# A change to a kernel

A Trainium2 kernel in raw Bass. Each change is traced through the code before it is run; then its result is given, and at the end why.

## The inputs

From the reference program:

~~~python
D_MODEL = 1024
BATCH = 1
SEQ = 512
DEPTH = 2
DEC_BATCH = 8
DEC_SEQ = 1
PAST_LEN = 2048
PAGE_SIZE = 128
N_MIXERS = 2
N_GMLP = (DEPTH + 1) // 2
N_ATT = DEPTH // 2
CHUNK = 128
GMLP_WIDTH = 2 * D_MODEL
GMLP_GROUPS = 8
GMLP_GROUP_DIM = GMLP_WIDTH // GMLP_GROUPS
N_HEADS = 16
HEAD_DIM = D_MODEL // N_HEADS
N_KV_HEADS = 4
GROUP = N_HEADS // N_KV_HEADS
IDX_HEADS = 8
IDX_DIM = 64
TOPK_MAX = 256
Q_BLOCK = 128
ROPE_THETA = 10000.0
IDX_SCALE = (IDX_DIM ** -0.5) * (IDX_HEADS ** -0.5)
ATT_SIZES = (N_HEADS * HEAD_DIM, N_KV_HEADS * HEAD_DIM, N_KV_HEADS * HEAD_DIM,
             IDX_HEADS * IDX_DIM, IDX_DIM, IDX_HEADS)
ATT_PROJ = sum(ATT_SIZES)
PEER_HEADS = 8
N_KEYS = 128
N_EXPERTS = N_KEYS * N_KEYS
PEER_TOPK = 16
PEER_KEY_DIM = 256
PEER_HALF = PEER_KEY_DIM // 2
PEER_BLOCK = 128
EPS = 1e-6
kernel_name = "gmlp_dsa_peer_hybrid_step"
~~~

The reference program's inputs, by name, type and shape:

~~~text
x_prompt: float32 [1, 512, 1024]
x_sample: float32 [8, 1, 1024]
cache_k: float32 [1, 160, 128, 4, 64]
cache_v: float32 [1, 160, 128, 4, 64]
cache_idx_k: float32 [1, 160, 128, 64]
page_table: int32 [8, 16]
norm_mix_g: float32 [2, 1024]
norm_ffn_g: float32 [2, 1024]
gmlp_w_in: float32 [1, 1024, 4096]
gmlp_v_g: float32 [1, 2048]
gmlp_w_s: float32 [1, 8, 128, 128]
gmlp_b_s: float32 [1, 8, 128]
gmlp_w_out: float32 [1, 2048, 1024]
att_w_in: float32 [1, 1024, 2120]
att_q_norm_g: float32 [1, 64]
att_k_norm_g: float32 [1, 64]
att_idx_k_norm_g: float32 [1, 64]
att_w_out: float32 [1, 1024, 1024]
peer_w_q: float32 [2, 1024, 2048]
peer_sub_k1: float32 [2, 128, 128]
peer_sub_k2: float32 [2, 128, 128]
peer_u: float32 [2, 16384, 1024]
peer_v: float32 [2, 16384, 1024]
~~~

## The kernel

This version passes the check below. Parts that the changes do not touch are left out, as marked.

~~~python
import math
from contextlib import ExitStack
import numpy as np
import concourse.bass as bass
from concourse import mybir
F32 = mybir.dt.float32
F32R = mybir.dt.float32r
BF16 = mybir.dt.bfloat16
U32 = mybir.dt.uint32
I32 = mybir.dt.int32
ALU = mybir.AluOpType
ACT = mybir.ActivationFunctionType
AX = mybir.AxisListType.X
P = 128
D = 1024
KC = D // P
TP, TS = 512, 8
T = TP + TS
HT = T // 2
NB = 5
BLOCK = [(b * P, P) for b in range(4)] + [(TP, TS)]
# ... lines 22 to 25 left out
NHEAD, NKV, HD, IH = 16, 4, 64, 8
PH, NK, TOPK = 8, 128, 16
# ... lines 28 to 36 stand in the diff
          ("att", 20), ("ao", 8), ("q1", HTN), ("s1", NK), ("y1", NK)]
BASE = {}
# ... lines 39 to 43 left out
DVE_TILES = {}
_t = 0
for _name, _n in PHASES:
    DVE_TILES[_name] = _t
    _t += {"w_out": 8, "s0": 0, "s1": 0}.get(_name, _n)
MIX_AFTER = [[]] * 4 + [[0], [1], [2], [3], [4], [5], [6, 7], [8], [9, 10], [11, 12], [13], [14, 15]]
ACT_TILES = {"s0": 0, "s1": NK}
class Count:
    def __init__(self):
        self.at = 0
    def up(self, by=1):
        self.at = self.at + by
        return by
# ... lines 57 to 73 left out
def build(nc, a, outs, layers=2):
# ... lines 75 to 77 left out
    with es:
        def sem(name):
            return es.enter_context(nc.semaphore(name))
        START = 16512
        def at(name, shape, dt, offset):
            assert offset + int(np.prod(shape[1:])) * mybir.dt.size(dt) <= 212800, (name, offset)
            return nc.alloc_sbuf_tensor_at(name, shape, dt, offset=START + offset)
        place = [0]
        def sb(name, shape, dt=F32):
            t = at(name, shape, dt, place[0])
            place[0] += (int(np.prod(shape[1:])) * mybir.dt.size(dt) + 31) // 32 * 32
            return t
        x = sb("x", [P, KC, T])
        h_at = place[0]
        h_hi = sb("h_hi", [P, KC, T], F32R)
        h_lo = sb("h_lo", [P, KC, T], F32R)
        g_hi = at("g_hi", [P, VT, T], F32R, h_at)
        raw = [sb(f"raw{r}", [P, KC, P]) for r in range(4)]
        w_hi = [sb(f"w_hi{r}", [P, KC, P], F32R) for r in range(2)]
        w_lo = [sb(f"w_lo{r}", [P, KC, P], F32R) for r in range(2)]
        ident = sb("ident", [P, P])
        ones = sb("ones", [P, P])
# ... lines 100 to 106 stand in the diff
        def region(start=None):
            p = [top if start is None else start]
            def take(name, shape, dt=F32):
                t = at(name, shape, dt, p[0])
                p[0] += (int(np.prod(shape[1:])) * mybir.dt.size(dt) + 31) // 32 * 32
                take.end = p[0]
                return t
            take.end = p[0]
            return take
        take = region()
# ... lines 117 to 131 left out
        vrstd = take("vrstd", [P, NB])
        mixb = take("mixb", [P, 2, T])
        wcaus = take("wcaus", [P, P])
# ... lines 135 to 141 stand in the diff
        work = take("work", [P, HTN, P])
        cand = at("cand", [P, PH, TOPK, TOPK], F32, sc_at)
        cwork = at("cwork", [P, PH, TOPK * TOPK], F32, work_at)
        hot = at("hot", [P, PH, TOPK, TOPK], F32, work_at)
        keyv = take("keyv", [P, HTN, TOPK])
        keyi = take("keyi", [P, HTN, TOPK], U32)
        keyf = take("keyf", [P, HTN, TOPK])
        topv = take("topv", [P, PH, TOPK])
        topd = take("topd", [P, PH, TOPK])
        topp = take("topp", [P, PH, TOPK], U32)
        row = take("row", [P, 2, PH, TOPK], U32)
# ... lines 153 to 175 stand in the diff
        qi_at = take.end
        qiT = take("qiT", [P, 4, T])
# ... lines 178 to 208 left out
        take = region(max(after_tiles, again_take.end))
# ... lines 210 to 242 left out
        passed = h_take("passed", [P, SK], BF16)
        tied = at("tied", [P, SK], F32, h_at)
# ... lines 245 to 251 stand in the diff
        acc_free_dve, acc_free_act = sem("acc_free_dve"), sem("acc_free_act")
        loaded, x_loaded = sem("loaded"), sem("x_loaded")
# ... lines 254 to 263 left out
        dve_step, act_step = sem("dve_step"), sem("act_step")
        gate_exp_in, gate_exp_done = sem("gate_exp_in"), sem("gate_exp_done")
        route_done, routeT_done = sem("route_done"), sem("routeT_done")
        slotT_done, hot_done, gate_mm = sem("slotT_done"), sem("hot_done"), sem("gate_mm")
        gate_taken = sem("gate_taken")
        gate_stored = [sem(f"gate_stored{r}") for r in range(2)]
# ... lines 270 to 276 stand in the diff
        rms_h_done, rope_done = sem("rms_h_done"), sem("rope_done")
        qM_ready, sel_ready = sem("qM_ready"), sem("sel_ready")
# ... lines 279 to 295 left out
        dest = {"ki": lambda j: kiT[:], "wi": lambda j: wiT[:], "qi": lambda j: qiT[:, j, :],
                "k": lambda j: kT2[:, j, :], "v": lambda j: vA[:, j, :], "q": lambda j: qA[:, j, :]}
# ... lines 298 to 304 stand in the diff
            def load(n, r):
                sp.dma_start(raw[r][:], a["slabs"][n].rearrange("p (c m) -> p c m", c=KC)).then_inc(
# ... lines 307 to 310 left out
            def next_load(q, r):
                sp.wait_ge(hi_done, q * 4 + (r - 3))
                sp.wait_ge(lo_done, q * 4 + (r - 3))
                load(q * 4 + r, r)
            def loads(first, last):
                with sp.Fori(first // 4, last // 4, 1) as q:
                    for r in range(4):
# ... lines 318 to 324 stand in the diff
                    n = q * 4 + r
                    sp.wait_ge(acc_free_act, n + (l * NK + 3))
                    sp.dma_start(act_d[l][n], gelu[:, r % 2, :]).then_inc(act_stored[r % 2], 16)
                def steps(count):
                    with sp.Fori(done[0] // 4, (done[0] + count) // 4, 1) as q:
                        for r in range(4):
                            step(q, r)
                    done[0] += count
                def store_gates(chunk, cpar, taken):
                    sp.wait_ge(gate_taken, taken)
                    sp.dma_start(gate_d[l][chunk], gout[cpar][:]).then_inc(gate_stored[cpar], 16)
                for b in range(4):
                    steps(12)
                    q1 = done[0] // 4
                    with sp.Fori(q1, q1 + P // HG // 4, 1) as q:
                        for r in range(4):
                            step(q, r)
                            if r % 2:
# ... lines 343 to 350 stand in the diff
                return sp.value_load(table[0:1, bass.ds(b * PAGES + u * UNIT + j, 1)], min_val=0, max_val=NPOOL - 1)
# ... lines 352 to 370 left out
        def _(pe):
            def slab(n, r, par, m_hi, m_lo, start=True, stop=True, free=None, made=None):
                pe.wait_ge(hi_done, n + 1)
                pe.wait_ge(lo_done, n + 1)
                if free is not None:
                    pe.wait_ge(*free)
                for c in range(KC):
                    if made is not None:
                        made(c)
                    for w, m in ((w_hi[r], m_hi), (w_hi[r], m_lo), (w_lo[r], m_hi)):
                        for half in range(2):
                            last = pe.matmul(acc[:, par, half, 0:HT], w[:, c, :],
# ... lines 383 to 388 stand in the diff
                    pe.wait_ge(sq_done, k * KC + c + 1)
                    for half in range(2):
                        last = pe.matmul(misc[:, half, 0:HT], ones[:], sq[:, c, half * HT:(half + 1) * HT],
                                         start=c == 0, stop=c == KC - 1)
                last.then_inc(sumsq_done, 1)
            def normed(k):
                def made(c):
                    pe.wait_ge(h_lo_even if c % 2 == 0 else h_lo_odd, k * KC // 2 + c // 2 + 1)
# ... lines 397 to 451 left out
            def linear(phase, k=None):
                def steps(i, made=None):
                    for r in range(4):
                        slab(i + (BASE[phase] + r), r % 2, r % 2, hh, hl,
                             free=(acc_free_dve, i + (DVE_TILES[phase] + r + 1)), made=made if r == 0 else None)
                if k is not None:
                    steps(0, normed(k))
                with pe.Fori(0 if k is None else 4, LEN[phase], 4) as i:
                    steps(i)
            def peer(l):
# ... lines 462 to 468 stand in the diff
                        s_slab(i, 1)
                    done[0] += count
                def gates(half, par):
                    pe.wait_ge(hot_done, half + 1)
                    for q in range(2):
                        pe.wait_ge(gate_taken, half * 2 + q + 1)
                        for j in range(4):
                            t = q * 4 + j
# ... lines 477 to 487 stand in the diff
                    for j in range(4):
                        for k in range(4):
                            ht = 4 * j + k
# ... lines 491 to 496 stand in the diff
                    for k in range(3):
# ... lines 498 to 511 stand in the diff
                def y_group(j, par):
                    for c in range(GRP):
                        m_hi = lambda k: y_hi[par][:, k, :]
# ... lines 515 to 522 stand in the diff
            def attention():
                base = BASE["att"]
# ... lines 525 to 704 left out
        def _(act):
# ... lines 706 to 714 left out
            def ahead(q, r, last=False):
                if not last:
                    split(q + 1 if r == 3 else q, (r + 1) % 4)
# ... lines 718 to 729 left out
            act.dma_start(ident[:], a["ident"]).then_inc(loaded, 16)
            act.dma_start(iota[:], a["iota"]).then_inc(loaded, 16)
            act.dma_start(vgain[:], a["vgain"].partition_broadcast(P)).then_inc(loaded, 16)
            act.dma_start(mbias[:].rearrange("p g t -> p (g t)"), a["mbias"].partition_broadcast(P)).then_inc(loaded, 16)
            act.dma_start(wsT[:], a["wsT"]).then_inc(loaded, 16)
            act.dma_start(wdiag[:], a["wdiag"]).then_inc(loaded, 16)
            act.dma_start(subk[:, 0:2, :], a["subk"][:, 0:2, :]).then_inc(subk_loaded, 16)
# ... lines 737 to 742 stand in the diff
            def v_steps(q, first):
# ... lines 744 to 782 left out
            def plain(phase, last=False):
                q0 = BASE[phase] // 4
                with act.Fori(q0, q0 + LEN[phase] // 4, 1) as q:
                    for r in range(4):
                        ahead(q, r)
            plain("w_out")
            norm(1, lambda c: (acc_free_dve, DVE_TILES["w_out"] + c + 3))
            plain("q0")
            def peer(l):
# ... lines 792 to 806 stand in the diff
                            s_step(q, r)
                    done[0] += count
                def take_gates(half, cpar, hpar, w=HG):
                    for q in range(2):
                        act.wait_ge(gate_mm, half * 2 + q + 1)
                        t0 = hpar * HG + q * 4
                        act.activation(gout[cpar][:, :, t0:t0 + 4].rearrange("p i t -> p t i"),
                                       misc[:, q, :].rearrange("p (t i) -> p t i", t=4),
                                       ACT.Copy).then_inc(gate_taken, 1)
# ... lines 816 to 883 stand in the diff
                    j = jh * 2 + par
                    if last < 2:
                        act.wait_ge(y_lo_done, j * GRP + (W0 + GRP))
                        load_group(j + 2, par)
                    for c in range(GRP):
                        ahead(j * 2 + (yq0 + c // 4), c % 4, last=(l == LAST_L and last == 3 and c == GRP - 1))
                        if last < 3:
                            if c == 0:
                                act.wait_ge(slab_done, j * GRP + BASE[f"y{l}"])
# ... lines 893 to 1031 left out
        def _(dve):
# ... lines 1033 to 1051 left out
            def halves(t):
                return t.rearrange("p (h t) -> p h t", h=2)
# ... lines 1054 to 1114 left out
            def top16(values, scratch, w, best, where, n):
                for k in range(n):
                    dve.max(best(k)[:, 0:8], values(k)).then_inc(dve_step, step.up())
                dve.wait_ge(dve_step, step.at)
                for k in range(n):
                    dve.max_index(where(k)[:, 0:8], best(k)[:, 0:8], values(k)).then_inc(dve_step, step.up())
                    dve.match_replace(scratch(k), best(k)[:, 0:8], values(k), LOW).then_inc(dve_step, step.up())
                dve.wait_ge(dve_step, step.at)
                for k in range(n):
                    dve.max(best(k)[:, 8:16], scratch(k)).then_inc(dve_step, step.up())
                dve.wait_ge(dve_step, step.at)
# ... lines 1126 to 1177 stand in the diff
                for t in range(HG):
                    dve.tensor_scalar(hot1[par][:, t, :], iota[:], idxT[:, 0, t0 + t:t0 + t + 1], None, ALU.is_equal)
                    last = dve.tensor_scalar(hot_gate[par][:, t, :], iota[:], idxT[:, 1, t0 + t:t0 + t + 1],
                                             gateT[:, t0 + t:t0 + t + 1], ALU.is_equal, ALU.mult)
                last.then_inc(hot_done, 1)
            def peer(l):
                if l:
                    dve.wait_ge(kv_out, 48)
# ... lines 1186 to 1214 stand in the diff
                        if not last:
# ... lines 1216 to 1222 stand in the diff
                    y_group(jh, 1, False)
                y_group(J // 2 - 1, 0, False)
                y_group(J // 2 - 1, 1, True)
            def attention():
                base = BASE["att"]
                n_norm, n_rot = [0], [0]
                dve.wait_ge(att_loaded, 16 * N_ATT)
                dve.wait_ge(h_lo_even, 3 * KC // 2)
# ... lines 1231 to 1448 left out
        def _(pool):
# ... lines 1450 to 1455 left out
            def ahead(q, r, last=False):
                if not last:
                    split(q + 1 if r == 3 else q, (r + 1) % 4)
            def plain(q0, count):
                with pool.Fori(q0, q0 + count, 1) as q:
                    for r in range(4):
                        ahead(q, r)
            def norm(k):
                for c in range(1, KC, 2):
                    pool.wait_ge(h_hi_done, k * KC + c + 1)
                    pool.tensor_tensor(h_lo[:, c, :], sq[:, c, :], h_hi[:, c, :].bitcast(F32),
                                       ALU.subtract).then_inc(h_lo_odd, 1)
# ... lines 1468 to 1473 left out
            plain(BASE["q0"] // 4, HTN // 4)
# ... lines 1475 to 1491 stand in the diff
                    if r >= 2:
                        for c in range(GRP // 2):
# ... lines 1494 to 1555 left out
    q, k, v, qi, ki, wi = np.split(w, np.cumsum([NHEAD * HD, NKV * HD, NKV * HD, IH * HD, HD]), axis=1)
# ... lines 1557 to 1561 left out
    half = HD // 2
# ... lines 1563 to 1569 left out
def layout(i, layers=2):
# ... lines 1571 to 1586 left out
    arrays = {
# ... lines 1588 to 1596 left out
        "wdiag": np.broadcast_to(ws[:, 0, 0][None, :, None], (TS, GROUPS, TS)),
# ... lines 1598 to 1604 stand in the diff
        ck, cik = np.asarray(i["cache_k"])[0], np.asarray(i["cache_idx_k"])[0]
# ... lines 1606 to 1633 left out
    arrays = layout(inputs)
# ... lines 1635 to 1643 left out
    ki = r["kiT_out"].T
    return (y[None, :TP], y[TP:, None], k[None, None, :TP], v[None, None, :TP], ki[None, None, :TP],
            k[None, TP:, None], v[None, TP:, None], ki[None, TP:, None], r["chunk_v_out"][None, :, None])
~~~

## The check

Each version is built for the chip and then run in the instruction-level simulator with its race detector on. The run must end, and the outputs must be finite and agree with the reference within bounds. A version can fail by a data race, a semaphore race, a deadlock, NaN or inf, wrong values, a read of memory that it has not written, or a refusal by the build. The simulator fills memory that was never written with NaN and refuses most reads of bytes that still belong to an earlier tile. The race detector takes semaphore waits and drains, with what follows from them, as order. Queue order serves between TensorE's matmuls and transposes, except in the row-tile case below; on another engine it does not order a compute instruction's write after an earlier compute instruction's read, whatever the distance. It also counts as data races, when nothing orders them, two engines on one PSUM bank and 32-partition quadrant, reads included; two matmuls from different row tiles of one tiling mode into one bank and quadrant; and two Pool instructions in which different Q7 cores both read or both write the same 16 partitions, the cores being counted from each operand's start partition. A wait on an engine's compute instruction covers its earlier compute instructions. Most reads of SBUF or PSUM bytes last written under another tensor's name are refused, padding included.

## Change 1, to the kernel above

~~~diff
--- before.py
+++ after.py
@@ -28,9 +28,9 @@
 HTN = 2 * PH
 SLOTS = PH * TOPK
 TG = 16
-NG = (T + TG - 1) // TG
-CHUNKS = [(NG + 1) // 2, NG // 2]
-TW = NG * TG
+NG = TP // TG
+NDB = TP // P
+SR = PH * TS
 GRP = 8
 LOW = -3.0e38
 PHASES = [("v_in", VT), ("u_in", VT), ("w_out", VT), ("q0", HTN), ("s0", NK), ("y0", NK),
@@ -100,7 +100,10 @@
         gains = sb("gains", [P, 4, KC])
         iota = sb("iota", [P, P])
         subk = sb("subk", [P, 4, P])
+        sel_t = sb("sel_t", [SR, TS])
+        ms_at = place[0]
         ms = sb("ms", [P, T])
+        rms_at = place[0]
         rms = sb("rms", [P, T])
         rstd = sb("rstd", [P, T])
         top = place[0]
@@ -135,7 +138,6 @@
         weye = take("weye", [TS, TS])
         take = region()
         qT = take("qT", [P, HTN, T])
-        take("gap", [P, 128])
         sc_at = take.end
         sc = take("sc", [P, HTN, P])
         work_at = take.end
@@ -153,23 +155,47 @@
         rowf = take("rowf", [P, 2, PH, TOPK])
         route = take("route", [P, 3, PH, TOPK])
         gsum = take("gsum", [P, 2, PH])
-        idxT = take("idxT", [P, 2, T])
-        gateT = take("gateT", [P, T])
-        take("y_gap", [P, 3 * T], BF16)
+        idxT = take("idxT", [P, 2, TP])
+        gateT = take("gateT", [P, TP])
+        keyvS = take("keyvS", [P, 2, TOPK])
+        keyiS = take("keyiS", [P, 2, TOPK], U32)
+        keyfS = take("keyfS", [P, 2, TOPK])
+        topvS = take("topvS", [P, 1, TOPK])
+        topdS = take("topdS", [P, 1, TOPK])
+        toppS = take("toppS", [P, 1, TOPK], U32)
+        rowS = take("rowS", [P, 2, 1, TOPK], U32)
+        rowfS = take("rowfS", [P, 2, 1, TOPK])
+        routeS = take("routeS", [P, 3, 1, TOPK])
+        gsumS = take("gsumS", [P, 2, 1])
+        expert = take("expert", [P, TOPK], U32)
+        dot = take("dot", [P, TOPK])
+        dot_act = take("dot_act", [P, TOPK])
+        qS = take("qS", [P, 2, SR])
         y_tail = take.end
-        gelu = take("gelu", [P, 2, T])
+        gelu = take("gelu", [P, 2, TP])
         HG = TG // 2
         hot1 = [take(f"hot1_{r}", [P, HG, P]) for r in range(2)]
         hot_gate = [take(f"hot_gate{r}", [P, HG, P]) for r in range(2)]
         gout = [take(f"gout{r}", [P, P, TG]) for r in range(2)]
+        rows_at = take.end
+        rows = [take(f"rows{r}", [P, D]) for r in range(2)]
+        h_rows = take("h_rows", [P, D])
+        v_sum = take("v_sum", [P, D])
+        hS = at("hS", [P, KC, SR], F32, ms_at)
+        scS = at("scS", [P, 2, P], F32, rms_at)
+        candS = at("candS", [P, 1, TOPK, TOPK], F32, rms_at)
+        workS = at("workS", [P, 2, P], F32, rms_at + 1024)
+        cworkS = at("cworkS", [P, 1, TOPK * TOPK], F32, rms_at + 1024)
+        hotS = at("hotS", [P, 1, TOPK, TOPK], F32, rms_at + 1024)
         take = region()
         abuf, gbuf = [None] * 2, [None] * 2
-        abuf[0], gbuf[0] = take("abuf0", [P, GRP, TW]), take("gbuf0", [P, NG, GRP, TG])
+        abuf[0], gbuf[0] = take("abuf0", [P, GRP, TP]), take("gbuf0", [P, NG, GRP, TG])
         assert take.end <= sc_at
-        y_hi = [take("y_hi0", [P, GRP, T], F32R), h_hi]
-        y_lo = [take("y_lo0", [P, GRP, T], F32R), h_lo]
+        y_hi = [take("y_hi0", [P, GRP, TP], F32R), h_hi]
+        y_lo = [take("y_lo0", [P, GRP, TP], F32R), h_lo]
         assert take.end <= y_tail
-        abuf[1], gbuf[1] = take("abuf1", [P, GRP, TW]), take("gbuf1", [P, NG, GRP, TG])
+        abuf[1], gbuf[1] = take("abuf1", [P, GRP, TP]), take("gbuf1", [P, NG, GRP, TG])
+        assert take.end <= rows_at
         take = region()
         kiT = take("kiT", [P, T])
         wiT = take("wiT", [P, T])
@@ -245,7 +271,7 @@
         assert h_take.end <= h_at + 2 * 4 * KC * T
         acc = es.enter_context(nc.psum_tensor("acc", [P, 2, 2, 512], F32))
         misc = es.enter_context(nc.psum_tensor("misc", [P, 4, 512], F32))
-        act_d = [nc.dram_tensor(f"act_d{l}", [NK, P, T], F32).ap() for l in range(2)]
+        act_d = [nc.dram_tensor(f"act_d{l}", [NK, P, TP], F32).ap() for l in range(2)]
         gate_d = [nc.dram_tensor(f"gate_d{l}", [NG, P, NK, TG], F32).ap() for l in range(2)]
         raw_loaded = [sem(f"raw_loaded{r}") for r in range(4)]
         hi_done, lo_done, slab_done = sem("hi_done"), sem("lo_done"), sem("slab_done")
@@ -270,7 +296,12 @@
         act_stored = [sem(f"act_stored{r}") for r in range(2)]
         group_loaded = [sem(f"group_loaded{r}") for r in range(2)]
         y_mult, y_hi_done, y_lo_done = sem("y_mult"), sem("y_hi_done"), sem("y_lo_done")
-        pad_done = sem("pad_done")
+        qS_done, s_sc_done, s_sc_taken = sem("qS_done"), sem("s_sc_done"), sem("s_sc_taken")
+        h_rows_done, h_rows_taken = sem("h_rows_done"), sem("h_rows_taken")
+        s_gate_in, s_gate_done, expert_done = sem("s_gate_in"), sem("s_gate_done"), sem("expert_done")
+        rows_loaded = [sem(f"rows_loaded{r}") for r in range(2)]
+        rows_used, dots_done, dot_act_done = sem("rows_used"), sem("dots_done"), sem("dot_act_done")
+        v_sum_done, s_y_done, s_y_added = sem("v_sum_done"), sem("s_y_done"), sem("s_y_added")
         stored = sem("stored")
         att_loaded, sqh_done, traw_done = sem("att_loaded"), sem("sqh_done"), sem("traw_done")
         hs_done, hs_taken, rot_done = sem("hs_done"), sem("hs_taken"), sem("rot_done")
@@ -298,7 +329,7 @@
         oS_tok_done, oS_turned = sem("oS_tok_done"), sem("oS_turned")
         ra_done, ra_used, rrms_done, rrms_used = sem("ra_done"), sem("ra_used"), sem("rrms_done"), sem("rrms_used")
         block = es.enter_context(nc.Block())
-        N_CONST = 8
+        N_CONST = 9
         N_ATT = 13
         @block.sync
         def _(sp):
@@ -318,7 +349,7 @@
                         next_load(q, r)
             def peer_loads(l, last):
                 q0 = BASE[f"s{l}"] // 4
-                H0 = l * (2 * NG - 1)
+                H0 = l * 2 * NG
                 done = [0]
                 def step(q, r):
                     next_load(q + (q0 + 1), r)
@@ -343,8 +374,6 @@
                                 half = q * 4 + (b * P // HG - 4 * q1 + r + H0)
                                 store_gates(q * 2 + (b * P // TG - 2 * q1 + r // 2), r // 2, half * 2 + 4)
                     done[0] += P // HG
-                steps(12)
-                store_gates(NG - 1, 0, 2 * (H0 + TP // HG) + 4)
                 steps(NK - done[0])
                 loads(BASE[f"s{l}"] + NK + 4, last)
             def page(b, u, j):
@@ -383,6 +412,16 @@
                                              m(c)[:, half * HT:(half + 1) * HT],
                                              start=start and c == 0 and w is w_hi[r] and m is m_hi,
                                              stop=stop and c == KC - 1 and w is w_lo[r])
+                last.then_inc(slab_done, 1)
+            def dense(n, r, par, m_hi, m_lo, free, made=None):
+                pe.wait_ge(hi_done, n + 1)
+                pe.wait_ge(lo_done, n + 1)
+                pe.wait_ge(*free)
+                for c in range(KC):
+                    for w, m in ((w_hi[r], m_hi), (w_hi[r], m_lo), (w_lo[r], m_hi)):
+                        last = pe.matmul(acc[:, par, 0, :], w[:, c, :], m(c)[:, 0:TP],
+                                         start=c == 0 and w is w_hi[r] and m is m_hi,
+                                         stop=c == KC - 1 and w is w_lo[r])
                 last.then_inc(slab_done, 1)
             def norm(k):
                 for c in range(KC):
@@ -462,7 +501,7 @@
                 base = BASE[f"s{l}"]
                 done = [0]
                 def s_slab(i, k):
-                    slab(i + (base + k), k % 2, k % 2, hh, hl, free=(acc_free_act, i + (ACT_TILES[f"s{l}"] + k + 1)))
+                    dense(i + (base + k), k % 2, k % 2, hh, hl, free=(acc_free_act, i + (ACT_TILES[f"s{l}"] + k + 1)))
                 def s_only(count):
                     with pe.Fori(done[0], done[0] + count, 2) as i:
                         s_slab(i, 0)
@@ -477,11 +516,26 @@
                             last = pe.matmul(misc[:, q, j * P:(j + 1) * P], hot1[par][:, t, :],
                                              hot_gate[par][:, t, :], start=True, stop=True)
                         last.then_inc(gate_mm, 1)
-                H0 = l * (2 * NG - 1)
+                H0 = l * 2 * NG
                 pe.wait_ge(acc_free_dve, DVE_TILES[f"q{l}"] + HTN + 2)
                 pe.wait_ge(subk_loaded, 16 * (l + 1))
-                for b, (t0, w) in enumerate(BLOCK):
-                    B = l * NB + b
+                pe.wait_ge(qS_done, l + 1)
+                for j in range(2):
+                    last = pe.matmul(acc[0:SR, 1, 0, j * P:(j + 1) * P], qS[:, j, :], subk[:, 2 * l + j, :],
+                                     start=True, stop=True)
+                last.then_inc(s_sc_done, 1)
+                for c in range(KC):
+                    last = pe.transpose(acc[0:SR, c // 4, 1, (c % 4) * P:(c % 4 + 1) * P], hS[:, c, :], ident[:])
+                last.then_inc(h_rows_done, 1)
+                for b, (t0, w) in enumerate(BLOCK[:NDB]):
+                    B = l * NDB + b
+                    if b == 3:
+                        pe.wait_ge(v_sum_done, l + 1)
+                        pe.wait_ge(h_rows_taken, l + 1)
+                        for c in range(KC):
+                            last = pe.matmul(acc[:, 0, 1, c * TS:(c + 1) * TS], v_sum[0:SR, c * P:(c + 1) * P],
+                                             sel_t[:], start=True, stop=True)
+                        last.then_inc(s_y_done, 1)
                     if b:
                         pe.wait_ge(gate_taken, 2 * (H0 + b * P // HG) + 2)
                         pe.wait_ge(slotT_done, B)
@@ -491,6 +545,8 @@
                             last = pe.matmul(misc[0:w, j, k * P:(k + 1) * P], qT[:, ht, t0:t0 + w],
                                              subk[:, 2 * l + ht % 2, :], start=True, stop=True)
                         last.then_inc(score_done, 1)
+                    if b == 0:
+                        pe.wait_ge(s_sc_taken, l + 1)
                     s_only(12)
                     pe.wait_ge(route_done, B + 1)
                     pe.wait_ge(score_taken, 4 * (B + 1))
@@ -498,14 +554,11 @@
                         last = pe.transpose(misc[:, 2, k * P:k * P + w],
                                             route[0:w, k].rearrange("p h k -> p (h k)"), ident[0:w, 0:w])
                     last.then_inc(routeT_done, 1)
-                    if b < 4:
-                        with pe.Fori(0, P // HG, 4) as i:
-                            for r in range(4):
-                                s_slab(i, done[0] + r)
-                                gates(i + (H0 + b * P // HG + r), r % 2)
-                        done[0] += P // HG
-                    else:
-                        gates(H0 + TP // HG, 0)
+                    with pe.Fori(0, P // HG, 4) as i:
+                        for r in range(4):
+                            s_slab(i, done[0] + r)
+                            gates(i + (H0 + b * P // HG + r), r % 2)
+                    done[0] += P // HG
                 s_only(NK - done[0])
                 base = BASE[f"y{l}"]
                 W0 = l * NK
@@ -515,8 +568,8 @@
                         m_lo = lambda k: y_lo[par][:, k, :]
                         if c == 0:
                             pe.wait_ge(y_lo_done, j * GRP + (W0 + GRP))
-                        slab(j * GRP + (base + c), c % 2, c % 2, m_hi, m_lo,
-                             free=(acc_free_dve, j * GRP + (DVE_TILES[f"y{l}"] + c + 1)))
+                        dense(j * GRP + (base + c), c % 2, c % 2, m_hi, m_lo,
+                              free=(acc_free_dve, j * GRP + (DVE_TILES[f"y{l}"] + c + 1)))
                 with pe.Fori(0, NK // GRP, 2) as j:
                     y_group(j, 0)
                     y_group(j + 1, 1)
@@ -737,6 +790,7 @@
             act.dma_start(subk[:, 2:4, :], a["subk"][:, 2:4, :]).then_inc(subk_loaded, 16)
             act.dma_start(wcaus[:], a["wcaus"]).then_inc(loaded, 16)
             act.dma_start(weye[:], a["weye"]).then_inc(loaded, 16)
+            act.dma_start(sel_t[:], a["sel_t"]).then_inc(loaded, 16)
             split(0, 0, first=True)
             act.wait_ge(x_loaded, 48)
             norm(0, None)
@@ -792,15 +846,14 @@
                 q0 = BASE[f"s{l}"] // 4
                 B0 = BASE[f"s{l}"]
                 done = [0]
-                H0 = l * (2 * NG - 1)
+                H0 = l * 2 * NG
                 def s_step(q, r):
                     ahead(q + q0, r)
                     n = q * 4 + r
                     par = r % 2
                     act.wait_ge(slab_done, n + (B0 + 1))
                     act.wait_ge(act_stored[par], (q * 2 + (l * NK // 2 + r // 2 + 1)) * 16)
-                    act.activation(gelu[:, par, :].rearrange("p (h t) -> p h t", h=2), acc[:, par, :, 0:HT],
-                                   ACT.Gelu_apprx_tanh).then_inc(acc_free_act, 1)
+                    act.activation(gelu[:, par, :], acc[:, par, 0, :], ACT.Gelu_apprx_tanh).then_inc(acc_free_act, 1)
                 def s_only(count):
                     with act.Fori(done[0] // 4, (done[0] + count) // 4, 1) as q:
                         for r in range(4):
@@ -816,68 +869,72 @@
                 J = NK // GRP
                 W0 = l * NK
                 def load_group(j, par):
-                    act.dma_start(abuf[par][:, :, 0:T], act_d[l][bass.ds(j * GRP, GRP)].rearrange("i p t -> p i t")).then_inc(
+                    act.dma_start(abuf[par][:], act_d[l][bass.ds(j * GRP, GRP)].rearrange("i p t -> p i t")).then_inc(
                         group_loaded[par], 16)
                     act.dma_start(gbuf[par][:], gate_d[l][:, :, bass.ds(j * GRP, GRP), :].rearrange(
                         "n p i t -> p n i t")).then_inc(group_loaded[par], 16)
                 def load_first():
-                    act.wait_ge(pad_done, 2 * l + 1)
                     for par in range(2):
                         act.wait_ge(act_stored[par], (l * NK // 2 + GRP // 2 + 1) * 16)
-                        act.wait_ge(gate_stored[par], (l * CHUNKS[par] + TP // TG // 2 + 1) * 16)
-                    act.dma_start(abuf[0][:, :, 0:T], act_d[l][0:GRP].rearrange("i p t -> p i t")).then_inc(
-                        group_loaded[0], 16)
-                    act.dma_start(gbuf[0][:, 0:NG - 1], gate_d[l][0:NG - 1, :, 0:GRP, :].rearrange(
-                        "n p i t -> p n i t")).then_inc(group_loaded[0], 16)
+                        act.wait_ge(gate_stored[par], ((l + 1) * NG // 2 + 1) * 16)
+                    load_group(0, 0)
                 def hi_part(j, c, par):
                     act.wait_ge(y_mult, j * GRP + (W0 + c + 1))
-                    act.activation(y_hi[par][:, c, :], abuf[par][:, c, 0:T], ACT.Copy).then_inc(y_hi_done, 1)
-                for b, (t0, w) in enumerate(BLOCK):
-                    B = l * NB + b
+                    act.activation(y_hi[par][:, c, 0:TP], abuf[par][:, c, :], ACT.Copy).then_inc(y_hi_done, 1)
+                act.wait_ge(s_sc_done, l + 1)
+                act.activation(scS[0:SR], acc[0:SR, 1, 0, 0:2 * P].rearrange("p (s i) -> p s i", s=2),
+                               ACT.Copy).then_inc(s_sc_taken, 1)
+                for b, (t0, w) in enumerate(BLOCK[:NDB]):
+                    B = l * NDB + b
                     for j in range(4):
                         act.wait_ge(score_done, 4 * B + j + 1)
                         act.activation(sc[0:w, 4 * j:4 * j + 4, :].rearrange("p k i -> p (k i)"),
                                        misc[0:w, j, :], ACT.Copy).then_inc(score_taken, 1)
+                    if b == 0:
+                        act.wait_ge(h_rows_done, l + 1)
+                        act.activation(h_rows[0:SR].rearrange("p (k d) -> p k d", k=2), acc[0:SR, :, 1, :],
+                                       ACT.Copy).then_inc(h_rows_taken, 1)
+                    if b == 2:
+                        act.wait_ge(dots_done, l + 1)
+                        act.activation(dot_act[0:SR], dot[0:SR], ACT.Gelu_apprx_tanh).then_inc(dot_act_done, 1)
                     s_only(8)
+                    if b == 1:
+                        act.wait_ge(s_gate_in, l + 1)
+                        act.activation(routeS[0:SR, 2], topdS[0:SR], ACT.Exp).then_inc(s_gate_done, 1)
                     act.wait_ge(gate_exp_in, B + 1)
                     act.activation(route[0:w, 2], topd[0:w], ACT.Exp).then_inc(gate_exp_done, 1)
-                    if b == 4:
-                        load_first()
                     s_only(4)
                     act.wait_ge(routeT_done, B + 1)
                     act.activation(idxT[:, :, t0:t0 + w], misc[:, 2, 0:2 * P].rearrange("p (k t) -> p k t", k=2)[:, :, 0:w],
                                    ACT.Copy).then_inc(act_step, step.up())
                     act.wait_ge(act_step, step.at)
                     act.activation(gateT[:, t0:t0 + w], misc[:, 2, 2 * P:2 * P + w], ACT.Copy).then_inc(slotT_done, 1)
-                    if b < 4:
-                        C0 = b * P // TG
-                        q1 = done[0] // 4
-                        with act.Fori(q1, q1 + P // HG // 4, 1) as q:
-                            for r in range(4):
-                                s_step(q, r)
-                                cpar = r // 2
-                                if r % 2 == 0:
-                                    act.wait_ge(gate_stored[cpar], (q + (C0 // 2 - q1 + 1 + l * CHUNKS[cpar])) * 16)
-                                half = q * 4 + (C0 * 2 - 4 * q1 + r + H0)
-                                take_gates(half, cpar, r % 2)
-                        done[0] += P // HG
-                    else:
-                        act.wait_ge(gate_stored[0], (NG // 2 + 1 + l * CHUNKS[0]) * 16)
-                        take_gates(H0 + TP // HG, 0, 0)
+                    C0 = b * P // TG
+                    q1 = done[0] // 4
+                    with act.Fori(q1, q1 + P // HG // 4, 1) as q:
+                        for r in range(4):
+                            s_step(q, r)
+                            cpar = r // 2
+                            if r % 2 == 0:
+                                act.wait_ge(gate_stored[cpar], (q + (C0 // 2 - q1 + 1 + l * NG // 2)) * 16)
+                            half = q * 4 + (C0 * 2 - 4 * q1 + r + H0)
+                            take_gates(half, cpar, r % 2)
+                    done[0] += P // HG
+                s_only(8)
+                load_first()
+                s_only(4)
                 assert NK - done[0] == 4
                 q = done[0] // 4
-                s_step(q, 0)
-                act.wait_ge(gate_stored[0], ((l + 1) * CHUNKS[0] + 1) * 16)
-                act.dma_start(gbuf[0][:, NG - 1], gate_d[l][NG - 1, :, 0:GRP, :]).then_inc(group_loaded[0], 16)
-                s_step(q, 1)
-                act.wait_ge(hot_done, H0 + 2 * NG - 1)
-                for r in (2, 3):
+                for r in range(4):
                     s_step(q, r)
-                    for c in range(GRP // 2):
-                        hi_part(0, (r - 2) * GRP // 2 + c, 0)
+                    if r >= 2:
+                        for c in range(GRP // 2):
+                            hi_part(0, (r - 2) * GRP // 2 + c, 0)
                 for par in range(2):
                     act.wait_ge(act_stored[par], ((l + 1) * (NK // 2) + 1) * 16)
-                act.wait_ge(pad_done, 2 * l + 2)
+                for par in range(2):
+                    act.wait_ge(gate_stored[par], ((l + 1) * NG // 2 + 1) * 16)
+                act.wait_ge(hot_done, H0 + 2 * NG)
                 load_group(1, 1)
                 yq0 = BASE[f"y{l}"] // 4
                 def y_group(jh, par, last):
@@ -1126,52 +1183,79 @@
                 for k in range(n):
                     dve.max_index(where(k)[:, 8:16], best(k)[:, 8:16], scratch(k)).then_inc(dve_step, step.up())
                 dve.wait_ge(dve_step, step.at)
+            def chosen(w, heads, values, scratch, kv, ki, kf, sums, sums2, tv, tp, td, rw, rwf, pick, out, exp_in):
+                top16(lambda k: values[0:w, k, :], lambda k: scratch[0:w, k, :], w, lambda k: kv[0:w, k, :],
+                      lambda k: ki[0:w, k, :], 2 * heads)
+                dve.tensor_copy(kf[0:w], ki[0:w]).then_inc(dve_step, step.up())
+                best = kv[0:w].rearrange("p (h s) k -> p s h k", s=2)
+                dve.tensor_tensor(sums[0:w], best[:, 0].unsqueeze(3).to_broadcast([w, heads, TOPK, TOPK]),
+                                  best[:, 1].unsqueeze(2).to_broadcast([w, heads, TOPK, TOPK]), ALU.add).then_inc(
+                    dve_step, step.up())
+                dve.wait_ge(dve_step, step.at)
+                top16(lambda k: sums[0:w, k].rearrange("p a b -> p (a b)"), lambda k: sums2[0:w, k, :], w,
+                      lambda k: tv[0:w, k, :], lambda k: tp[0:w, k, :], heads)
+                dve.tensor_tensor(td[0:w], tv[0:w], tv[0:w, :, 0:1].to_broadcast([w, heads, TOPK]),
+                                  ALU.subtract).then_inc(exp_in, 1)
+                dve.tensor_scalar(rw[0:w, 0], tp[0:w], 4, None, ALU.logical_shift_right).then_inc(dve_step, step.up())
+                dve.tensor_scalar(rw[0:w, 1], tp[0:w], 15, None, ALU.bitwise_and).then_inc(dve_step, step.up())
+                dve.wait_ge(dve_step, step.at)
+                dve.tensor_copy(rwf[0:w], rw[0:w]).then_inc(dve_step, step.up())
+                dve.wait_ge(dve_step, step.at)
+                numbers = kf[0:w].rearrange("p (h s) k -> p s h k", s=2)
+                for s in range(2):
+                    dve.tensor_tensor(pick[0:w].rearrange("p h k a -> p (h k) a"),
+                                      rwf[0:w, s].rearrange("p h k -> p (h k)").unsqueeze(2).to_broadcast(
+                                          [w, heads * TOPK, TOPK]),
+                                      iota[0:w, 0:TOPK].unsqueeze(1).to_broadcast([w, heads * TOPK, TOPK]),
+                                      ALU.is_equal).then_inc(dve_step, step.up())
+                    dve.wait_ge(dve_step, step.at)
+                    dve.tensor_tensor(pick[0:w], pick[0:w],
+                                      numbers[:, s].unsqueeze(2).to_broadcast([w, heads, TOPK, TOPK]),
+                                      ALU.mult).then_inc(dve_step, step.up())
+                    dve.wait_ge(dve_step, step.at)
+                    dve.tensor_reduce(out[0:w, s], pick[0:w], AX, ALU.add).then_inc(dve_step, step.up())
+                    dve.wait_ge(dve_step, step.at)
+            def shares(w, heads, out, total):
+                dve.tensor_reduce(total[0:w, 0], out[0:w, 2], AX, ALU.add).then_inc(dve_step, step.up())
+                dve.wait_ge(dve_step, step.at)
+                dve.reciprocal(total[0:w, 1], total[0:w, 0]).then_inc(dve_step, step.up())
+                dve.wait_ge(dve_step, step.at)
+                return dve.tensor_tensor(out[0:w, 2], out[0:w, 2],
+                                         total[0:w, 1].unsqueeze(2).to_broadcast([w, heads, TOPK]), ALU.mult)
             def routing(l, b):
                 t0, w = BLOCK[b]
-                B = l * NB + b
+                B = l * NDB + b
                 dve.wait_ge(score_taken, 4 * (B + 1))
-                if b == 4:
-                    dve.memset(abuf[0][:, :, T:TW], 0.0).then_inc(pad_done, 1)
-                if b or l:
+                if B:
                     dve.wait_ge(routeT_done, B)
-                top16(lambda k: sc[0:w, k, :], lambda k: work[0:w, k, :], w, lambda k: keyv[0:w, k, :],
-                      lambda k: keyi[0:w, k, :], HTN)
-                dve.tensor_copy(keyf[0:w], keyi[0:w]).then_inc(dve_step, step.up())
-                kv = keyv[0:w].rearrange("p (h s) k -> p s h k", s=2)
-                dve.tensor_tensor(cand[0:w], kv[:, 0].unsqueeze(3).to_broadcast([w, PH, TOPK, TOPK]),
-                                  kv[:, 1].unsqueeze(2).to_broadcast([w, PH, TOPK, TOPK]), ALU.add).then_inc(
-                    dve_step, step.up())
-                dve.wait_ge(dve_step, step.at)
-                top16(lambda k: cand[0:w, k].rearrange("p a b -> p (a b)"), lambda k: cwork[0:w, k, :], w,
-                      lambda k: topv[0:w, k, :], lambda k: topp[0:w, k, :], PH)
-                dve.tensor_tensor(topd[0:w], topv[0:w], topv[0:w, :, 0:1].to_broadcast([w, PH, TOPK]),
-                                  ALU.subtract).then_inc(gate_exp_in, 1)
-                dve.tensor_scalar(row[0:w, 0], topp[0:w], 4, None, ALU.logical_shift_right).then_inc(dve_step, step.up())
-                dve.tensor_scalar(row[0:w, 1], topp[0:w], 15, None, ALU.bitwise_and).then_inc(dve_step, step.up())
-                dve.wait_ge(dve_step, step.at)
-                dve.tensor_copy(rowf[0:w], row[0:w]).then_inc(dve_step, step.up())
-                dve.wait_ge(dve_step, step.at)
-                kf = keyf[0:w].rearrange("p (h s) k -> p s h k", s=2)
-                for s in range(2):
-                    dve.tensor_tensor(hot[0:w].rearrange("p h k a -> p (h k) a"),
-                                      rowf[0:w, s].rearrange("p h k -> p (h k)").unsqueeze(2).to_broadcast(
-                                          [w, SLOTS, TOPK]),
-                                      iota[0:w, 0:TOPK].unsqueeze(1).to_broadcast([w, SLOTS, TOPK]),
-                                      ALU.is_equal).then_inc(dve_step, step.up())
-                    dve.wait_ge(dve_step, step.at)
-                    dve.tensor_tensor(hot[0:w], hot[0:w], kf[:, s].unsqueeze(2).to_broadcast([w, PH, TOPK, TOPK]),
-                                      ALU.mult).then_inc(dve_step, step.up())
-                    dve.wait_ge(dve_step, step.at)
-                    dve.tensor_reduce(route[0:w, s], hot[0:w], AX, ALU.add).then_inc(dve_step, step.up())
-                    dve.wait_ge(dve_step, step.at)
+                chosen(w, PH, sc, work, keyv, keyi, keyf, cand, cwork, topv, topp, topd, row, rowf, hot, route,
+                       gate_exp_in)
                 dve.wait_ge(gate_exp_done, B + 1)
-                dve.tensor_reduce(gsum[0:w, 0], route[0:w, 2], AX, ALU.add).then_inc(dve_step, step.up())
-                dve.wait_ge(dve_step, step.at)
-                dve.reciprocal(gsum[0:w, 1], gsum[0:w, 0]).then_inc(dve_step, step.up())
-                dve.wait_ge(dve_step, step.at)
-                dve.tensor_tensor(route[0:w, 2], route[0:w, 2],
-                                  gsum[0:w, 1].unsqueeze(2).to_broadcast([w, PH, TOPK]), ALU.mult).then_inc(
-                    route_done, 1)
+                shares(w, PH, route, gsum).then_inc(route_done, 1)
+            def sample_routing(l):
+                dve.wait_ge(s_sc_taken, l + 1)
+                chosen(SR, 1, scS, workS, keyvS, keyiS, keyfS, candS, cworkS, topvS, toppS, topdS, rowS, rowfS, hotS,
+                       routeS, s_gate_in)
+                dve.scalar_tensor_tensor(expert[0:SR], routeS[0:SR, 0, 0], float(NK), routeS[0:SR, 1, 0], ALU.mult,
+                                         ALU.add).then_inc(expert_done, 1)
+            def sample_dot(l, k):
+                if k == 0:
+                    dve.wait_ge(h_rows_taken, l + 1)
+                else:
+                    dve.wait_ge(rows_used, l * 2 * TOPK + k)
+                dve.wait_ge(rows_loaded[k % 2], 16 * (l * TOPK + k // 2 + 1))
+                dve.tensor_tensor_reduce(out=v_sum[0:SR], in0=rows[k % 2][0:SR], in1=h_rows[0:SR], scale=1.0, scalar=0.0,
+                                         op0=ALU.mult, op1=ALU.add, accum_out=dot[0:SR, k:k + 1]).then_inc(rows_used, 1)
+            def sample_value(l, k):
+                j = l * 2 * TOPK + TOPK + k
+                weight = dot_act[0:SR, k:k + 1]
+                dve.wait_ge(rows_loaded[k % 2], 16 * (j // 2 + 1))
+                if k == 0:
+                    dve.tensor_scalar(v_sum[0:SR], rows[0][0:SR], weight, None, ALU.mult).then_inc(rows_used, 1)
+                else:
+                    dve.wait_ge(rows_used, j)
+                    dve.scalar_tensor_tensor(v_sum[0:SR], rows[k % 2][0:SR], weight, v_sum[0:SR], ALU.mult,
+                                             ALU.add).then_inc(rows_used, 1)
             def one_hots(half, t0, par, first):
                 if not first:
                     dve.wait_ge(gate_mm, half * 2 - 2)
@@ -1186,29 +1270,55 @@
                 else:
                     dve.wait_ge(vout, 16)
                 q_tiles(l)
-                H0 = l * (2 * NG - 1)
-                for b, (t0, w) in enumerate(BLOCK):
-                    B = l * NB + b
+                H0 = l * 2 * NG
+                dve.wait_ge(acc_free_dve, DVE_TILES[f"q{l}"] + HTN + 2)
+                eight = [P, KC, PH, TS]
+                dve.tensor_tensor(hS[:].rearrange("p c (h t) -> p c h t", h=PH),
+                                  h_hi[:, :, TP:T].bitcast(F32).unsqueeze(2).to_broadcast(eight),
+                                  h_lo[:, :, TP:T].bitcast(F32).unsqueeze(2).to_broadcast(eight), ALU.add)
+                dve.tensor_copy(qS[:].rearrange("p s (h t) -> p s h t", h=PH),
+                                qT[:, :, TP:T].rearrange("p (h s) t -> p s h t", s=2)).then_inc(qS_done, 1)
+                for b, (t0, w) in enumerate(BLOCK[:NDB]):
+                    B = l * NDB + b
+                    if b == 1:
+                        sample_routing(l)
                     routing(l, b)
+                    if b == 1:
+                        dve.wait_ge(s_gate_done, l + 1)
+                        shares(SR, 1, routeS, gsumS).then_inc(dve_step, step.up())
+                    if b == 2:
+                        dve.wait_ge(dot_act_done, l + 1)
+                        dve.tensor_tensor(dot_act[0:SR], dot_act[0:SR], routeS[0:SR, 2, 0], ALU.mult).then_inc(
+                            dve_step, step.up())
+                        dve.wait_ge(dve_step, step.at)
                     dve.wait_ge(slotT_done, B + 1)
-                    for r in range(max(w // HG, 1)):
+                    for r in range(w // HG):
                         half = H0 + t0 // HG + r
                         one_hots(half, t0 + r * HG, r % 2, half < 2)
+                        if b == 1:
+                            sample_dot(l, r)
+                        if b == 2:
+                            sample_value(l, r)
+                    if b == 1:
+                        dve.wait_ge(rows_used, l * 2 * TOPK + TOPK)
+                        dve.sem_inc(dots_done, 1)
+                    if b == 2:
+                        dve.wait_ge(rows_used, (l + 1) * 2 * TOPK)
+                        dve.sem_inc(v_sum_done, 1)
+                dve.wait_ge(s_y_done, l + 1)
+                dve.tensor_tensor(x[:, :, TP:T], x[:, :, TP:T],
+                                  acc[:, 0, 1, 0:KC * TS].rearrange("p (c t) -> p c t", c=KC), ALU.add).then_inc(s_y_added, 1)
                 W0 = l * NK
                 J = NK // GRP
                 GL0 = l * (J // 2)
                 def weigh(j, jh, c, par):
                     if c == 0:
-                        dve.wait_ge(group_loaded[par], jh * 32 + (32 * (GL0 + 1) + (16 * (l + 1) if par == 0 else 0)))
+                        dve.wait_ge(group_loaded[par], jh * 32 + 32 * (GL0 + 1))
                     dve.tensor_tensor(abuf[par][:, c, :].rearrange("p (n t) -> p n t", t=TG),
                                       abuf[par][:, c, :].rearrange("p (n t) -> p n t", t=TG),
                                       gbuf[par][:, :, c, :], ALU.mult).then_inc(y_mult, 1)
                 for c in range(GRP):
                     weigh(0, 0, c, 0)
-                for par in range(2):
-                    dve.wait_ge(act_stored[par], ((l + 1) * (NK // 2) + 1) * 16)
-                    dve.wait_ge(gate_stored[par], ((l + 1) * CHUNKS[par] + 1) * 16)
-                dve.memset(abuf[1][:, :, T:TW], 0.0).then_inc(pad_done, 1)
                 def y_group(jh, par, last):
                     for c in range(GRP):
                         j = jh * 2 + par
@@ -1216,7 +1326,7 @@
                             weigh(j + 1, jh + par, c, 1 - par)
                         dve.wait_ge(slab_done, j * GRP + (BASE[f"y{l}"] + c + 1))
                         dve.wait_ge(acc_free_dve, j * GRP + (DVE_TILES[f"y{l}"] + c + 2 - GRP + 1))
-                        dve.tensor_tensor(halves(x[:, c, :]), halves(x[:, c, :]), acc[:, c % 2, :, 0:HT],
+                        dve.tensor_tensor(x[:, c, 0:TP], x[:, c, 0:TP], acc[:, c % 2, 0, :],
                                           ALU.add).then_inc(acc_free_dve, 1)
                 with dve.Fori(0, J // 2 - 1, 1) as jh:
                     y_group(jh, 0, False)
@@ -1475,17 +1585,39 @@
             def peer(l):
                 q0 = BASE[f"s{l}"] // 4
                 done = 0
-                for b, (t0, w) in enumerate(BLOCK):
-                    plain(q0 + done // 4, 3)
-                    done += 12
-                    if b < 4:
-                        plain(q0 + done // 4, P // HG // 4)
-                        done += P // HG
+                def fetch(of, l, k, j):
+                    if j >= 2:
+                        pool.wait_ge(rows_used, j - 1)
+                    pool.indirect_dma_start(out=rows[k % 2][0:SR, :], out_offset=None, in_=a[f"{of}{l}"],
+                                            in_offset=bass.IndirectOffsetOnAxis(ap=expert[0:SR, k:k + 1], axis=0)).then_inc(
+                        rows_loaded[k % 2], 16)
+                for b in range(NDB):
+                    if b not in (1, 2):
+                        plain(q0 + done // 4, 3 + P // HG // 4)
+                        done += 12 + P // HG
+                        continue
+                    j0 = l * 2 * TOPK + (TOPK if b == 2 else 0)
+                    of = "u" if b == 1 else "v"
+                    plain(q0 + done // 4, 2)
+                    if b == 1:
+                        pool.wait_ge(expert_done, l + 1)
+                    fetch(of, l, 0, j0)
+                    fetch(of, l, 1, j0 + 1)
+                    done += 8
+                    plain(q0 + done // 4, 1)
+                    done += 4
+                    for r in range(P // HG):
+                        ahead(q0 + (done + r) // 4, r % 4)
+                        if r < TOPK - 2:
+                            fetch(of, l, r + 2, j0 + r + 2)
+                    done += P // HG
+                plain(q0 + done // 4, (NK - 4 - done) // 4)
+                done = NK - 4
                 W0 = l * NK
                 J = NK // GRP
                 def low_part(j, c, par):
                     pool.wait_ge(y_hi_done, j * GRP + (W0 + c + 1))
-                    pool.tensor_tensor(y_lo[par][:, c, :], abuf[par][:, c, 0:T], y_hi[par][:, c, :].bitcast(F32),
+                    pool.tensor_tensor(y_lo[par][:, c, 0:TP], abuf[par][:, c, :], y_hi[par][:, c, 0:TP].bitcast(F32),
                                        ALU.subtract).then_inc(y_lo_done, 1)
                 for r in range(4):
                     ahead(q0 + done // 4, r)
@@ -1598,7 +1730,11 @@
         "wcaus": (s <= t).astype(f),
         "weye": np.eye(TS, dtype=f),
         "subk": keys,
+        "sel_t": np.tile(np.eye(TS, dtype=f), (PH, 1)),
     }
+    for l in range(layers):
+        arrays[f"u{l}"] = np.asarray(i["peer_u"])[l]
+        arrays[f"v{l}"] = np.asarray(i["peer_v"])[l]
     if layers == 2:
         cos, sin, swap = rotary()
         g = np.stack([np.tile(np.asarray(i[n])[0], 2) for n in ("att_q_norm_g", "att_k_norm_g", "att_idx_k_norm_g")], 1)
~~~

### Trace

1. The diff, hunk by hunk.
- Constants: `NG = TP // TG` = 32, `NDB` = 4, `SR` = 64. `CHUNKS` and `TW` go.
- SBUF: `sel_t`; `hS` over `ms`; `scS`, `candS`, `workS`, `cworkS`, `hotS` over `rms`. Both gaps go. New `...S` tiles, `expert`, `dot`, `dot_act`, `qS`, `rows`, `h_rows`, `v_sum`. `gelu`, `abuf`, `y_hi`, `y_lo` narrow to 512 columns.
- DRAM and semaphores: `act_d` narrows, `pad_done` goes, sample semaphores arrive, `N_CONST` = 9.
- SP: fifth block goes.
- PE: `dense`, sample scores (acc bank 2), h transposes (banks 1 and 3), result matmul (bank 1).
- ACT: PSUM copies, exp, gelu, later `load_first`.
- DVE: `chosen`/`shares`, sample routing, dot, value, the x add.
- Pool: indirect fetches and a new split schedule.
- Host: `sel_t`, `u{l}`, `v{l}`.

2. Is there space? x takes 16640 and h_hi/h_lo 33280, giving 49920. raw gives 66304, w_hi/w_lo 82688, ident/ones 83712. gains 128, iota 512, subk 2048, sel_t 32 and three 2080-byte tiles give top = 92672. Relative to top: qT 33280, sc 41472, work 49664, key tiles 52736, top tiles 54272, row/rowf 56320, route 57856, gsum 57920, idxT 62016, gateT 64064. The S tiles through gsumS end at 65120, expert/dot/dot_act at 65312, qS at 65824 (`y_tail`). gelu ends at 69920, hot tiles at 86304, gout at 102688, rows/h_rows/v_sum at 119072. The sum 211744 is below 212800. abuf0/gbuf0 end at 32768 ≤ 33280, y_lo0 at 65536 ≤ 65824, abuf1/gbuf1 at 98304 ≤ 102688. The other regions that start from `top` start 32 bytes later; their totals are left out.

3. Do the overlays fit and stay ordered? hS is 2048 bytes in the 2080 of ms. scS/candS use rms 0..1023 and workS/cworkS/hotS use 1024..2047, so rstd is untouched. In `chosen`, `candS` is written after `top16` ends on `dve.wait_ge(dve_step, step.at)`, so the scS reads are finished. hotS follows the second `top16` the same way. ACT writes scS after `s_sc_done`, which follows `qS_done` from DVE. Every S tile is written on partitions 0..63 under its own name before its read.

4. Sample scores. `qS` reads `qT[:, :, TP:T]` after `acc_free_dve` reaches the full q count. The column is h*8+t, and half s meets `subk[:, 2 * l + j, :]`, matching `ht % 2` in the old form. Each output is [64,128]; the two matmuls share bank 2 with start on both. The Trainium skill's PSUM page says `first_mm` clears bits, not data; neither accumulates later, so both results stay. The earlier hS write has no increment, but `qS_done` on the following instruction covers it.

5. Can PE overwrite these banks too soon? Dense slabs write `acc[:, par, 0, :]`, banks 0 and 2, after `pe.wait_ge(s_sc_taken, l + 1)`. Banks 1 and 3 hold hS transposes; ACT reads them after `h_rows_done`. At b = 3 PE writes bank 1 after `h_rows_taken` and `v_sum_done`. DVE reads it after `s_y_done`. The y phase uses half 0 only, and later slabs wait on `acc_free_dve` increments behind that read. No bank conflict appears.

6. Are h_rows columns right? Chunk c lands at (c//4)*512 + (c%4)*128 = c*128, matching an expert row if x is laid out by d = c*128+p. The result matmul contracts 64 rows of `v_sum` with `sel_t`, row h*8+t having a one at t: a sum over heads, output [128,8] at column c*8. DVE adds exactly that to `x[:, :, TP:T]`.

7. Expert numbers. `expert` = first*128 + second, at most 16383, exact in fp32 and written as uint32. Pool waits `expert_done` before the first fetch. For layer 1, DVE rewrites `expert` after all layer-0 loads were waited on through `rows_loaded`.

8. The row ring. Fetch j waits `rows_used` ≥ j-1, so use j-2 of the same slot is complete. Trips at l = 0: j = 0,1 need none; j = 2 waits 1; j = 15 waits 14; j = 16 waits 15; j = 31 waits 30. At l = 1, j = 32 waits 31. Dot k waits `16 * (l * TOPK + k // 2 + 1)`: k = 0 gives 16, k = 15 gives 128. Value k = 0 has j = 16 and waits 144, the ninth load of slot 0. One load per slot semaphore is in flight, so the DMA page's warning about two DMAs filling one count does not apply.

9. Same-engine hazards on DVE. Dot k ≥ 1 waits `rows_used` before writing `v_sum` again. The end of b = 1 waits all 16 before value 0. Value k waits j before its in-place update. The `dot_act` multiply reads `routeS[0:SR, 2, 0]`, written by `shares`; routing 2 waits on a later `dve_step` total in between. `sem_inc(dots_done, 1)` is a sequencer matter, and the PSUM page warns that such an increment is no completion signal. Here `dve.wait_ge(rows_used, l * 2 * TOPK + TOPK)` stands before it, and likewise for `v_sum_done`, so completion is already known.

10. Can Pool's blocking waits form a cycle? At b = 1 Pool has run 28+8 splits, then waits `expert_done`. DVE reaches that after block 0, needing slabs only to 27. ACT runs slabs 28..35 and waits `s_gate_in`, also from sample routing. Pool's third group then leads to slab 40. In the loop, trip r prepares slab 41+r and then waits for dot r. Dot r follows one-hot r, which needs gates of r-2 and hence slabs to 38+r. At r = 13 the last fetch (15) waits dot 13, and trips 14 and 15 only split. At b = 2 Pool prepares through slab 64 and then waits for dots 14 and 15, which need block-1 gates only. ACT waits `dots_done` after copying block-2 scores, and DVE posts it before routing 2. PE at b = 3 waits `v_sum_done`, needing block-2 gates only. No cycle closes.

11. Slab and gate counts. Four blocks of 28 give 112. Pool adds 12 and 4; ACT 8, 4 and 4; PE and SP 16. Halves per layer are 64, so H0 = 64l. With the initial 2, SP's `half * 2 + 4` for half 1 is 6, both halves taken. `gate_stored` per parity is 16 stores plus the initial one: `((l + 1) * NG // 2 + 1) * 16`. The last store is issued at slab 111, before ACT waits at slab 119. `group_loaded` gets 32 per group: jh*32 + 32*(GL0+1) is exact without the former extra 16.

12. Overlays for y. load_group(0,0) covers qT only, whose last PE reads were passed through `score_done`. y_hi0 and y_lo0 cover routing and sample tiles, whose DVE uses precede `y_mult`; PE reads of route and qS were passed earlier. abuf1 waits for both `act_stored` and `gate_stored` totals and `hot_done` ≥ 64(l+1). Hot reads by PE precede the gate copies. The rows lie above abuf1.

13. Removed padding. All 512 columns of abuf come from `act_d`, with 32 gate chunks of 16. Thus nothing reads an unwritten tail, and the removed `pad_done` waits have no increment left over. h_hi/h_lo columns 512..519 are read into hS before y reuses columns 0..511.

14. `sel_t` makes nine constant loads, matching `N_CONST = 9`; the waits using it are left out, as are the total semaphore count and the weight layout.

15. Ranking: no fault is established. The riskiest new access is the indirect load rewriting `rows[k % 2]`, closed by `pool.wait_ge(rows_used, j - 1)`; the tightest allocation summed in step 2 closes with 1056 bytes. Remaining risk lies in left-out attention allocations and builder handling of the new instructions. The forecast is a pass.

Verdict before the run: it passes the check (chance of passing: 77 in 100).

### Result

The version passed the check. It also gave the right result on a Trainium2 chip.

## Why change 1 passed

A near version failed with a data race:

~~~text
RaceCondition: Single-core race (core 0)
WRITE(v_sum_129) without proper synchronization with prior op WRITE(v_sum_129) which is DVE instruction #735, but this WRITE is only synchronized with DVE instructions through #717.
Prior Instruction I-17930 : DVE TENSOR_TENSOR_REDUCE wait:S[rows_loaded0]>=16 out=[dt.float32@v_sum_129_set:[[1024, 64], [1, 1024]], dt.float32@dot_116_set:[[16, 64], [1, 1]]] in=[dt.float32@rows0_126_set:[[1024, 64], [1, 1024]], dt.float32@h_rows_128_set:[[1024, 64], [1, 1024]], 0, 1] isa_opcode=174 verify=True op_name=TENSOR_TENSOR_REDUCE rd1_en=True subdim=0 shape=CustomDveShape.TTSS imm2=0.0 row=1 perf_max=0 stateful=False 
[cut]
~~~

From that version to this one:

~~~diff
--- before.py
+++ after.py
@@ -1242,4 +1242,6 @@
                 if k == 0:
                     dve.wait_ge(h_rows_taken, l + 1)
+                else:
+                    dve.wait_ge(rows_used, l * 2 * TOPK + k)
                 dve.wait_ge(rows_loaded[k % 2], 16 * (l * TOPK + k // 2 + 1))
                 dve.tensor_tensor_reduce(out=v_sum[0:SR], in0=rows[k % 2][0:SR], in1=h_rows[0:SR], scale=1.0, scalar=0.0,
~~~

The easiest place to break is `v_sum`. In `sample_dot` every `tensor_tensor_reduce` names `out=v_sum[0:SR]`, although only `dot[0:SR, k:k + 1]` is wanted. Sixteen DVE instructions per layer therefore write the same [64, 1024] bytes. Slot semaphores do not order each of them after the one before: `rows_loaded[k % 2]` reports a DMA, not the previous dot.

The line that holds is `dve.wait_ge(rows_used, l * 2 * TOPK + k)`. Dots 0 to k-1 give k increments in the layer, on top of 32 per earlier layer, so dot k starts after dot k-1 has completed.

The near version lacks exactly that `else` branch. Its message names two writes of `v_sum_129`. The prior is the TENSOR_TENSOR_REDUCE I-17930, DVE instruction #735, waiting `rows_loaded0` at 16, which is dot 0; the later write, likely dot 1, is synchronized only through #717.

The rule comes from the message and the check: a later DVE write over an earlier DVE write needs a wait that covers it or an explicit drain. `sample_value` has its own wait, `dve.wait_ge(rows_used, j)`, and value 0 follows the wait for all 16 dots.

This version gave the right result on the chip. The near version on a chip: not run.

The trace in hindsight. The forecast was right. Step 9 decided it: "Dot k ≥ 1 waits `rows_used` before writing `v_sum` again" is the line the near version lacks. Two side remarks are false. Step 1 lists a "later `load_first`", yet before and after the change it stands behind the same slab, 119 (four blocks of 28, then `s_only(8)`). Step 3 says that every S tile is written on partitions 0..63, but `hS[:]` and `qS[:]` are written on all 128, as the matmuls and transposes that read them need. Neither touches the forecast. Step 15 ranked the `rows[k % 2]` reload as riskiest; the near run bears on the `v_sum` writes instead. Step 3 did not check the hand-over of `ms` and `rms` from the norm, whose lines are left out. Step 6 rested on an assumed layout of x, and steps 2 and 14 left the attention regions, the constant waits and the semaphore total open. The pass settles these for the build and the simulator, and the chip result confirms the values there.

To carry over. When a fused DVE reduce is repeated with a throwaway full-size output, check that each repeat waits for the previous one or that an explicit drain stands between, since the discarded output is still a write to the same bytes and, in this kernel, the semaphore of the row's DMA does not order it after the previous repeat.
